# A change to a kernel

A Trainium2 kernel in raw Bass. Each change is traced through the code before it is run; then its result is given, and at the end why.

## The inputs

From the reference program:

~~~python
D_MODEL = 1024
BATCH = 1
SEQ = 512
DEPTH = 2
GRID_W = 64
CTX_LEN = 256
RMS_EPS = 1e-6
N_MOD = 6
SHORT_W = 3
HY_WIDTH = 512
HY_EMB = 33
HY_FF = 64
HY_FAST = 0.3
HY_SLOW = 1.5
HY_TARGET = 1e-2
HY_SHIFT = 0.05
ML_HEADS = 4
ML_HEAD_DIM = 128
ML_WIDTH = ML_HEADS * ML_HEAD_DIM
ML_CHUNK = 64
IN0_COLS = 3 * HY_WIDTH + 4 * ML_WIDTH + 4 * ML_HEADS
MLA_HEADS = 8
MLA_NOPE = 128
MLA_ROPE = 64
MLA_V = 128
MLA_Q_RANK = 384
MLA_KV_RANK = 256
MLA_SCALE = (MLA_NOPE + MLA_ROPE) ** -0.5
ROPE_AXIS = MLA_ROPE // 2
ROPE_BASE = 10000.0
Q_BLOCK = 128
D_FF = 2816
F32 = jnp.float32
DEPTH_2 = 1
HEAD_DIM = 64
N_Q_HEADS = 8
N_KV_HEADS = 2
GQA_GROUP = N_Q_HEADS // N_KV_HEADS
ATTN_W = N_Q_HEADS * HEAD_DIM
KV_W = N_KV_HEADS * HEAD_DIM
ROPE_THETA = 10000.0
SSD_HEAD_DIM = 64
SSD_HEADS = 8
SSD_W = SSD_HEADS * SSD_HEAD_DIM
SSD_GROUPS = 2
HEADS_PER_GROUP = SSD_HEADS // SSD_GROUPS
D_STATE = 64
D_CONV = 7
CONV_CH = SSD_W + 2 * SSD_GROUPS * D_STATE
CHUNK = 128
D_EXPERT = 512
def setup_inputs(seed=0):
    out = dict(first_inputs(seed))
    for name, value in second_inputs(seed + 1).items():
        if name != "x":
            out[name + "_2"] = value
    return out
def setup_inputs(seed=0):
    import zlib
    import numpy as np
    out = dict(_drawn_inputs(seed))
    spreads = {}
    factors = {'norm_mix_0': 4.984,
     'norm_ffn_0': 2.771,
     'hy_conv_b': 5.659,
     'hy_fb1': 8.0,
     'hy_fb2': 5.563,
     'hy_freq': 8.0,
     'ml_norm_g': 28.648,
     'ffn_conv_b_0': 4.866,
     'norm_mix_1': 8.0,
     'norm_ffn_1': 3.035,
     'mla_q_norm': 8.0,
     'mla_kv_norm': 4.447,
     'ffn_conv_b_1': 4.506,
     'b_gate_2': 3.68,
     'q_norm_w_2': 8.0,
     'k_norm_w_2': 8.0,
     'ssd_norm_w_2': 2.727,
     'b_router_group_2': 11.186,
     'b_router_expert_2': 23.15,
     'norm_ffn_w_2': 4.046}
    for name, (base, spread) in spreads.items():
        noise = np.random.default_rng([zlib.crc32(name.encode()), seed]).standard_normal(out[name].shape)
        drawn = base * np.exp(spread * noise) if base else spread * noise
        out[name] = jnp.asarray(drawn.astype(out[name].dtype))
    for name, factor in factors.items():
        out[name] = (out[name] * factor).astype(out[name].dtype)
    return out
~~~

## The kernel

This version passes the check below. Parts that the changes do not touch are left out, as marked.

~~~python
from contextlib import ExitStack, contextmanager
import math
import numpy as np
import concourse.bass as bass
from concourse import mybir
F32 = mybir.dt.float32
F32R = mybir.dt.float32r
U32 = mybir.dt.uint32
ACT = mybir.ActivationFunctionType
ALU = mybir.AluOpType
AX = mybir.AxisListType
P = 128
D = 1024
DT = D // P
CTX = 256
LAT = 512
# ... lines 17 to 19 left out
N_MOD = 6
# ... lines 21 to 25 left out
ML_W = 512
# ... lines 27 to 33 left out
GRID_W = 64
EPS = 1e-6
BANK = 512
# ... lines 37 to 41 left out
N_EXPERTS = 16
D_EXPERT = 512
ROWS = 64
# ... lines 45 to 55 left out
COL = {}
_at = 0
for _name, _n in VECTORS:
    COL[_name] = _at
    _at += _n
N_COLS = _at
CONSTS = [("ident", 128), ("ones64", 128), ("onecol", 127), ("s_le_t", 128), ("s_ge_t", 128),
          ("rot_gqa", 128), ("eps", 1), ("first", 4)]
CAT = {}
_at = 0
for _name, _n in CONSTS:
    CAT[_name] = _at
# ... lines 68 to 71 left out
H_LOW_AT = DT * T
H_HIGH_AT = 2 * DT * T
WORK_AT = 3 * DT * T
# ... lines 75 to 81 left out
        self.whole = k.plain(low_at, tiles, width)
# ... lines 83 to 85 left out
class Kernel:
    def __init__(self, nc, ctx, dram):
        self.nc, self.ctx, self.dram = nc, ctx, dram
        def sb(name, cols):
            return ctx.enter_context(nc.sbuf_tensor(name, [P, cols], F32))
# ... lines 91 to 95 left out
        self.arena, self.ring = self.words(WORK_AT, MEM), self.words(RING_AT, MEM)
        self.vec = sb("vec", N_COLS)
        self.cst = sb("cst", N_CONST)
        self.mod = sb("mod", N_MOD * DT * 2)[:, :].rearrange("p (n c) -> p n c", c=2)
        self.mod_next = sb("mod_next", N_MOD * DT * 2)[:, :].rearrange("p (n c) -> p n c", c=2)
        self.gain = sb("gain", 2 * DT * 2)[:, :].rearrange("p (a k c) -> p a k c", a=2, c=2)
        self.silu_c = sb("silu_c", DT * 2)[:, :].rearrange("p (k c) -> p k c", c=2)
        self.row = sb("row", T)
        self.made = sb("made", 48)
# ... lines 105 to 111 stand in the diff
        self.back_in = [ctx.enter_context(nc.semaphore(f"back_in{s}")) for s in range(8)]
        self.ps = ctx.enter_context(nc.psum_tensor("ps", [P, 8 * BANK], F32))
        self.n_stage, self.used, self.ahead = 0, 0, []
        self.sems = [[ctx.enter_context(nc.semaphore(f"{n}_{s}")) for s in range(66)] for n in ("even", "odd")]
# ... lines 116 to 118 left out
    def sem(self, name):
        self.used += 1
        return self.sems[self.n_stage % 2][self.used - 1]
# ... lines 122 to 131 left out
    def const(self, name, width=None, at=0):
        n = dict(CONSTS)[name] if width is None else width
        return self.cst[:, CAT[name] + at:CAT[name] + at + n]
    def bank(self, b, n=BANK, at=0):
        return self.ps[:, b * BANK + at:b * BANK + at + n]
    def pair(self, p):
        return self.ps[:, 2 * p * BANK + BANK - CTX:(2 * p + 2) * BANK]
    def words(self, a, b):
        (start, tensor), = [(start, tensor) for start, end, tensor in self.slabs if start <= a and b <= end]
        return tensor[:, a - start:b - start]
# ... lines 142 to 146 left out
    def plain(self, at, tiles, width):
        return self.words(at, at + tiles * width).rearrange("p (k t) -> p k t", t=width)
# ... lines 149 to 154 left out
        self.engine, self.sem, self.n, self.base = engine, sem, 0, 0
    def link(self, instruction):
        self.n += 1
        instruction.then_inc(self.sem, 1)
        self.engine.wait_ge(self.sem, self.base + self.n)
    def turn(self, i, per_turn):
        self.n, self.base = 0, i * per_turn
# ... lines 162 to 168 left out
        at = MEM - 3 * n * width
        self.at = at - WORK_AT
# ... lines 171 to 175 left out
        self.base = 0
# ... lines 177 to 183 left out
    def begin(self, sp, before=None):
# ... lines 185 to 188 left out
    def load(self, sp, begun=False):
# ... lines 190 to 203 left out
def keep_running(k, n=8, bank=7):
    for _ in range(n):
        k.nc.tensor.matmul(k.bank(bank, 2 * P), k.const("ident"), k.cst[:, 0:2 * P], start=True, stop=True)
# ... lines 207 to 224 left out
    for a, b, kind in spans:
# ... lines 226 to 238 left out
        at = kk * width + col
# ... lines 240 to 243 left out
class Norm:
# ... lines 245 to 249 left out
        self.root, self.inverse = k.made[:, 0:self.n], k.made[:, 8:8 + self.n]
# ... lines 251 to 285 left out
    def shift(self, act):
        k = self.k
        act.wait_ge(self.summed, 1)
        k.nc.scalar.activation(self.root, self.columns, ACT.Sqrt, bias=k.const("eps"), scale=1.0 / D).then_inc(self.rooted, 1)
        for kk in range(DT):
            act.wait_ge(self.scaled, kk + 1)
            for a, n in self.segs:
                c = 0 if a else 1
                whole = k.h[:, kk, a:a + n]
                last = k.nc.scalar.activation(whole, whole, ACT.Identity, scale=self.gain_of(kk, c),
                                              bias=self.shift_of(kk, c) if self.shift_of else 0.0)
# ... lines 297 to 306 left out
            k.nc.vector.tensor_scalar(self.diagonal[:, at:at + P], k.const("ident"), self.inverse[:, a:a + 1], None,
                                      ALU.mult).then_inc(self.drawn, 1)
# ... lines 309 to 320 left out
class Background:
# ... lines 322 to 339 left out
    def add(self, dve, p, q, vectors, landed, stepped, steps, eaten):
        for kk in range(DT):
# ... lines 342 to 347 left out
            for c in range(vectors):
# ... lines 349 to 351 left out
                else:
                    done = self.k.nc.vector.scalar_tensor_tensor(out=total, in0=tile, scalar=by, in1=total, op0=ALU.mult,
# ... lines 354 to 375 left out
    def finish(self, dve, mod):
        k, both = self.k, self.BOTH
        dve.wait_ge(self.lined, 2 + 8 * DT // self.UNITS)
        bias = k.vec[:, COL[f"ada_b_{self.layer}"]:COL[f"ada_b_{self.layer}"] + N_MOD * DT]
# ... lines 380 to 388 left out
        self.weighted = k.h
# ... lines 390 to 427 left out
        k.nc.scalar.activation(self.root, self.columns, ACT.Sqrt, bias=k.const("eps"), scale=1.0 / D).then_inc(self.rooted, 1)
        act.wait_ge(self.mean_made, 1)
        k.nc.scalar.activation(self.root, self.mean, ACT.Sqrt, bias=k.const("eps"), scale=1.0 / D).then_inc(self.second_rooted, 1)
# ... lines 431 to 437 left out
        k, V = self.k, self.k.nc.vector
        self.chain.engine = dve
        link = self.chain.link
# ... lines 441 to 447 left out
        for diagonal, inverse in ((self.diagonal, self.inverse), (self.first_diagonal, self.first_inverse)):
            for a in range(self.n):
                at = self.t0 + a * P
                V.tensor_scalar(diagonal[:, at:at + P], k.const("ident"), inverse[:, a:a + 1], None, ALU.mult).then_inc(self.drawn, 1)
# ... lines 452 to 468 left out
def latent_norms(k, x, norms):
    nc = k.nc
    k.stage()
    V = nc.vector
    squares = k.h_top
    names = ("squared", "added", "summed", "rooted", "inverted", "drawn", "spread_done", "scaled", "rounded")
    squared, added, summed, rooted, inverted, drawn, spread_done, scaled, rounded = (k.sem(n) for n in names)
# ... lines 476 to 481 left out
    sums, root, inverse = k.bank(7, columns), k.made[:, 0:columns], k.made[:, 16:16 + columns]
# ... lines 483 to 536 left out
                V.tensor_scalar(diagonal[:, a * P:(a + 1) * P], k.const("ident"), inverse[:, a:a + 1], None,
                                ALU.mult).then_inc(drawn, 1)
# ... lines 539 to 567 left out
def opening(k):
# ... lines 569 to 579 left out
    done, held, turned_rows, stepped, summed = (k.sem(w) for w in ("done", "held", "turned_rows", "stepped", "summed"))
    turned, kept, squared, added, closed = (k.sem(w) for w in ("turned", "kept", "squared", "added", "closed"))
    steps = 2 * DT
    with k.block() as block:
# ... lines 584 to 682 left out
        def _(dve):
# ... lines 684 to 711 left out
            bias = k.vec[:, COL["ada_b_0"]:COL["ada_b_0"] + n].unsqueeze(2).to_broadcast([P, n, 2])
# ... lines 713 to 732 left out
def project_conv(k, weights, dst, conv_w, conv_b, silu, taps=3, segs=SEGS, norm=None, then=None, also=(), begun=False):
# ... lines 734 to 740 left out
    middle, summed, extra = k.sem("middle"), k.sem("summed"), k.sem("extra")
# ... lines 742 to 936 left out
    at = WORK_AT + FFT * T
    inner = Pair(k, at, at + 2 * LAT, 2, LAT)
    product, rounded, cut, summed = [k.sem("product0"), k.sem("product1")], k.sem("rounded"), k.sem("cut"), k.sem("summed")
# ... lines 940 to 996 left out
def project_residual(k, weights, x_in, mod_index, segs, mod=None):
# ... lines 998 to 1003 left out
    with k.block() as block:
# ... lines 1005 to 1025 left out
        def _(dve):
# ... lines 1027 to 1029 left out
            def turn(i, last):
                for p in range(2):
# ... lines 1032 to 1035 left out
                    for a, w in segs:
                        x = k.x[:, n, a:a + w]
                        gate = 1.0 if mod_index is None else mod[:, bass.ds(n + mod_index * DT, 1), 0 if a else 1]
                        done = nc.vector.scalar_tensor_tensor(out=x, in0=k.pair(p)[:, a:a + w], scalar=gate, in1=x,
# ... lines 1040 to 1055 left out
        self.turned = [k.area(8 * T, 4, HY), k.area(8 * T + 4 * HY, 2, HY)]
# ... lines 1057 to 1060 left out
        self.before = [(self.tab[j], d["hy_dft_lat"][j]) for j in range(4)] + [
            (self.decay, d["hy_decay_lat"]), (self.decay_ctx, d["hy_decay_ctx"]),
            (self.fw1, d["hy_fw1"]), (self.fw2, d["hy_fw2"]), (self.fw3, d["hy_fw3"]),
            (self.z[:, CTX:T], d["hy_pos_lat"]), (self.z[:, 0:CTX], d["hy_pos_ctx"])]
# ... lines 1065 to 1067 left out
    V = nc.vector
# ... lines 1069 to 1078 left out
    at = {group: n for n, group in enumerate(groups)}
    of_act = [group[0] in ("turn", "forward") for group in groups]
    cleared = [(by_act if mine else by_dve, of_act[:n + 1].count(mine)) for n, mine in enumerate(of_act)]
    def bank(group, part=0, n=BANK):
        return k.bank(2 * (at[group] % 4) + part, n)
# ... lines 1084 to 1217 left out
def project_act(k, weights, dst, func, bias, segs, kt=DT, x=None, norm=None, then=None, also=(), first_norm=False):
# ... lines 1219 to 1221 left out
        kind, more = (NormOfNorm, (k.pair(3),)) if first_norm else (Norm, ())
# ... lines 1223 to 1295 left out
    at = MEM - 3 * kt * width if at is None else at
# ... lines 1297 to 1350 left out
        chain.link(nc.vector.scalar_tensor_tensor(out=acc, in0=acc, scalar=1.0 / n, in1=sq, op0=ALU.add, op1=ALU.mult))
    chain.link(nc.vector.scalar_tensor_tensor(out=acc, in0=acc, scalar=1.0, in1=e, op0=ALU.add, op1=ALU.mult))
# ... lines 1353 to 1365 left out
    at = 20 * T + 6 * 516
    states = [k.arena[:, at + b * 645:at + (b + 1) * 645].rearrange("p (n v) -> p n v", v=P + 1) for b in range(2)]
    at += 1296
    top, at = k.arena[0:ROWS, at:at + T], at + T
    line, at = k.arena[:, at:at + T], at + T
    borders, at = k.arena[0:ROWS, at:at + 12], at + 16
    spots, at = k.arena[0:ROWS, at:at + 96], at + 96
    kw, at = k.area(at, 3, T), at + 3 * T
    qe, at = k.area(at, 2, T), at + 2 * T
    weights, at = k.area(at, 2, T), at + 2 * T
    gate_w = Pair(k, WORK_AT + at - 2 * T + 128, WORK_AT + at - 2 * T + 256, 1, P)
    gate_raw = k.area(at - 2 * T, 1, P)[:, 0, :]
    probs, at = k.area(at, 2, T), at + 2 * T
    rel, at = Pair(k, WORK_AT + at, WORK_AT + at + T, 1, T), at + 2 * T
    fade, at = Pair(k, WORK_AT + at, WORK_AT + at + T, 1, T), at + 2 * T
    masks = [k.rounded_words(WORK_AT + at + d * P, WORK_AT + at + (d + 1) * P) for d in range(2)]
    ident = k.rounded_words(WORK_AT + at + 2 * P, WORK_AT + at + 3 * P)
    assert at + 3 * P <= MEM - WORK_AT
    h_tok = k.area(4 * T, 6, ML_W)
# ... lines 1385 to 1388 left out
    e, inv, sq, acc, logf, bias, k_scale, keep, floor, den = small
    raw = k.row[:, 480:576]
    ss, root = k.row[:, 576:600], k.row[:, 600:624]
# ... lines 1392 to 1399 left out
    summed = by_gate(k.bank(3, 48))
# ... lines 1401 to 1408 left out
        at = 8 * c + 4 * d + h
# ... lines 1410 to 1428 left out
     squared, rooted, scaled, turned, merged, cut, hy_low) = (k.sem(s) for s in names)
# ... lines 1430 to 1459 left out
                last = nc.tensor.transpose(k.bank(2, 16, 16 * c), line[0:16, c * P:(c + 1) * P], k.cst[0:16, CAT["ident"]:CAT["ident"] + 16])
# ... lines 1461 to 1484 left out
                nc.tensor.transpose(k.bank(1, ROWS, c * ROWS), top[:, c * P:(c + 1) * P], k.cst[0:ROWS, CAT["ident"]:CAT["ident"] + ROWS])
# ... lines 1486 to 1656 left out
            V.tensor_copy(ident, k.const("ident")).then_inc(masked, 1)
# ... lines 1658 to 1770 left out
    def __init__(self, probs, turned, score_banks, turn_banks, out_banks, ahead, idle_bank=None):
        self.probs, self.turned, self.idle_bank = probs, turned, idle_bank
# ... lines 1773 to 1782 left out
    probs, turned = rooms.probs, rooms.turned
    n_probs, n_scores, n_turns = len(probs), len(rooms.score_banks), len(rooms.turn_banks)
    names = ("scored", "peak", "raised", "normed", "t_done", "t_high", "t_kept", "o_done", "o_high", "o_kept")
    scored, peak, raised, normed, t_done, t_high, t_kept, o_done, o_high, o_kept = (k.sem(s) for s in names)
# ... lines 1787 to 1790 left out
        at = b * P % run
# ... lines 1792 to 1830 left out
                    nc.tensor.matmul(rooms.idle_bank[:, 0:2 * P], k.const("ident"), k.cst[:, 0:2 * P], start=True, stop=True)
# ... lines 1832 to 1835 left out
                    last = nc.tensor.transpose(turn_bank(u)[:, b * P:(b + 1) * P], probs_block(u, b), k.const("ident"))
# ... lines 1837 to 1956 left out
def rotate_split(k, parts, cos, sin, scratch, plain=()):
    nc = k.nc
    k.stage()
    partner, summed, rounded = k.sem("partner"), k.sem("summed"), k.sem("rounded")
# ... lines 1961 to 2002 left out
def mla(k, norm):
# ... lines 2004 to 2016 left out
    turned = [Pair(k, H_LOW_AT + b * 24 * P, H_LOW_AT + b * 24 * P + 12 * P, 6, 2 * P) for b in range(2)]
# ... lines 2018 to 2043 left out
def heads(k, x, gain_col, cos, sin, parts, plain, at):
# ... lines 2045 to 2053 left out
    root, inverse = (k.arena[0:n_heads, at + j * LAT:at + (j + 1) * LAT] for j in range(2))
# ... lines 2055 to 2188 left out
def state_space(k, xbc, z, raw, y_pair):
# ... lines 2190 to 2204 left out
    ident = k.rounded_words(at + 2 * P, at + 3 * P)
# ... lines 2206 to 2209 left out
    root = k.arena[:, 24064:24576]
# ... lines 2211 to 2223 left out
    def rows_of(h):
# ... lines 2225 to 2234 left out
    with k.block() as block:
        @block.tensor
        def _(pe):
# ... lines 2238 to 2257 left out
            every = k.const("onecol", 1, 63).to_broadcast([P, P])
# ... lines 2259 to 2378 left out
        def _(dve):
# ... lines 2380 to 2395 left out
            def grow(d):
                step = by_row(dt)[:, :, 8 * d:8 * d + 8].unsqueeze(3).to_broadcast([P, 4, 8, 64])
# ... lines 2398 to 2501 left out
def second_mixer(k, norm):
# ... lines 2503 to 2508 left out
    turned = [Pair(k, H_HIGH_AT + 4096 + b * 1024, H_LOW_AT + 4096 + b * 1024, 4, 2 * P) for b in range(2)]
# ... lines 2510 to 2538 left out
    merged = Pair(k, H_LOW_AT, H_HIGH_AT, DT, T)
    split(k, whole_tiles(merged, [k.h_top[:, n, CTX:T] for n in range(DT)], CTX))
    project_residual(k, "w_out_2", merged, None, SEG_LAT)
SLOTS = 128
OVER = 7
EXPERT_TILES = N_EXPERTS + OVER
UP_CHUNKS, DOWN_CHUNKS = 4, 2
# ... lines 2546 to 2552 stand in the diff
    def __init__(self, k):
        self.order = []
        for t in range(EXPERT_TILES + 1):
            if t < EXPERT_TILES:
# ... lines 2557 to 2576 left out
def chunk_row(e, c):
    if c < UP_CHUNKS:
        return c if e == 0 else 6 * e + ROW_STEP[c]
    return 94 + c - UP_CHUNKS if e == N_EXPERTS - 1 else 6 * e + ROW_STEP[c]
def experts(k, out):
    nc = k.nc
    k.stage()
# ... lines 2584 to 2590 stand in the diff
    at = ring.end
    gate = [k.words(at + b * D_EXPERT, at + (b + 1) * D_EXPERT) for b in range(2)]
    at += 2 * D_EXPERT
    inner = [Pair(k, at + b * 2 * D_EXPERT, at + b * 2 * D_EXPERT + D_EXPERT, 4, SLOTS) for b in range(2)]
    assert at + 4 * D_EXPERT <= MEM
    gain_rows, spots = (k.words(H_LOW_AT + 8192 + j * D, H_LOW_AT + 8192 + (j + 1) * D) for j in range(2))
    back = [k.plain(WORK_AT + j * 4 * D, 4, D) for j in range(2)]
    rooms = [k.words(at + 4 * D_EXPERT, MEM), k.row[:, SLOTS:T]]
    def room(*shape):
        n = int(np.prod(shape))
        i = 0 if n <= rooms[0].shape[1] else 1
        a, rooms[i] = rooms[i][:, 0:n], rooms[i][:, n:]
        assert a.shape[1] == n
        if len(shape) == 2:
            return a.rearrange("p (a b) -> p a b", b=shape[1])
        return a.rearrange("p (a g e) -> p a g e", g=shape[1], e=shape[2]) if len(shape) == 3 else a
    w = room(DT * 20)
    sum_sq, root = room(4), room(4)
    logits, g_top, g_exp, g_sum, g_hot = room(4, 20), room(4), room(4, 4), room(4), room(4, 4)
    mixed, fine, top1, hot1, rest, top2, hot2 = room(4, 4, 4), room(4, 4), room(4), room(4, 4), room(4, 4), room(4), room(4, 4)
    gap, p1, p2, rank, best = room(4), room(4), room(4), room(4, 4), room(4)
    pick1, pick2, picks, place, at1 = room(4, 4, 4), room(4, 4, 4), room(4, 4, 4), room(4, 16), room(4, 16)
# ... lines 2613 to 2638 stand in the diff
    def spread(a, shape=(P, 4, 4)):
        return a.unsqueeze(2).to_broadcast(list(shape))
    with k.block() as block:
# ... lines 2642 to 2649 stand in the diff
                sp.dma_start(ring.raw[c], k.dram["moe"][chunk_row(t, part)]).then_inc(ring.landed[c], 16)
# ... lines 2651 to 2665 stand in the diff
                sp.wait_ge(scattered[b], 16 * ((EXPERT_TILES + 1 - b) // 2))
            sp.wait_ge(ring.used, n_chunks)
            for a in range(4):
                for j in range(2):
                    row = j * LAT + a * P
                    sp.dma_start(back[j][:, a, :], k.y_rows[row:row + P, :]).then_inc(k.back_in[2 * a + j], 16)
            for a in range(4):
                sp.wait_ge(added, a + 1)
                sp.dma_start(out[a * P:(a + 1) * P, :], x_tok[:, a, :]).then_inc(delivered, 16)
            sp.wait_ge(delivered, 64)
        @block.gpsimd
        def _(pool):
            pool.iota(slot_from, [[SLOTS, 16]], base=-1, channel_multiplier=0, allow_small_or_imprecise_dtypes=True).then_inc(counted, 1)
# ... lines 2679 to 2703 stand in the diff
                    pool.wait_ge(seen_turned, 2 * t + 2)
                    gather(t + PICKED)
                pool.wait_ge(y_kept, 2 * t + 2)
                pool.indirect_dma_start(k.y_rows, bass.IndirectOffsetOnAxis(ap=to_row[:, t:t + 1], axis=0), y[t % 2], None,
                                        bounds_check=2 * LAT - 1, oob_is_err=False).then_inc(scattered[t % 2], 16)
        @block.tensor
        def _(pe):
            ident = k.const("ident")
            for a in range(4):
                for half in range(2):
                    for d in range(4):
                        last = nc.tensor.transpose(k.bank(2 * a + half, P, d * P),
# ... lines 2716 to 2753 stand in the diff
                n = 2 * t + half
                if n:
                    pe.wait_ge(seen_ready, n)
                for d in range(4):
                    at = (4 * half + d) * P
                    last = nc.tensor.transpose(k.bank(7, P, d * P), picked[t % PICKED][:, at:at + P], ident)
                last.then_inc(seen_turned, 1)
            def up(t, pair, c):
                pe.wait_ge(ring.ready, c + 2)
# ... lines 2763 to 2767 left out
                last.then_inc(ring.used, 2)
# ... lines 2769 to 2777 left out
            for t in range(EXPERT_TILES + 1):
# ... lines 2779 to 2796 left out
                if t < EXPERT_TILES:
                    pe.wait_ge(gated, t + 1)
                    if t:
                        pe.wait_ge(inner_ready, t)
# ... lines 2801 to 2804 left out
        def _(act):
            for a in range(4):
                act.wait_ge(turned, 2 * a + 2)
                nc.scalar.copy(x_tok[:, a, 512:1024], k.bank(2 * a + 1)).then_inc(tok_kept[1], 1)
            for h in range(2):
                act.wait_ge(tok_kept[h], 4)
            for a in range(4):
# ... lines 2812 to 2824 stand in the diff
                    if c >= ring.SPLIT:
                        act.wait_ge(ring.used, c - ring.SPLIT + 1)
                    nc.scalar.copy(ring.parts[:, c % ring.SPLIT, 0, :], ring.raw[c % ring.RAW]).then_inc(ring.rounded, 1)
            def seen_part(t, half):
                if t == EXPERT_TILES:
                    return
                act.wait_ge(seen_turned, 2 * t + half + 1)
                if t >= 2 and half == 0:
                    act.wait_ge(ring.used, ring.up_end(t - 2))
# ... lines 2834 to 2839 stand in the diff
            for t in range(EXPERT_TILES + 1):
                if t < EXPERT_TILES:
                    high(c, 2)
                    seen_part(t + 1, 0)
                    act.wait_ge(ring.used, ring.up_end(t))
# ... lines 2845 to 2854 left out
                if t > 0:
                    for half in range(DOWN_CHUNKS):
                        act.wait_ge(ring.used, ring.down_end(t - 1, half))
                        if t >= 3 and half == 0:
                            act.wait_ge(scattered[(t - 1) % 2], 16 * ((t - 1) // 2))
                        nc.scalar.copy(y[(t - 1) % 2][:, half * 512:(half + 1) * 512], k.bank(4 + half)).then_inc(y_kept, 1)
# ... lines 2861 to 2864 left out
                if t < EXPERT_TILES:
                    act.wait_ge(gate_turned, t + 1)
                    if t >= 2:
                        act.wait_ge(ring.used, ring.down_end(t - 2))
                    nc.scalar.copy(inner[t % 2].high[:, :, :], k.bank(6).rearrange("p (d s) -> p d s", s=SLOTS)).then_inc(inner_high, 1)
        @block.vector
# ... lines 2871 to 2901 stand in the diff
                link(V.tensor_tensor(rank, values, spread(top), ALU.is_equal))
                link(V.tensor_tensor(rank, rank, first, ALU.mult))
# ... lines 2904 to 2911 stand in the diff
            in_group = g_hot.unsqueeze(3).to_broadcast([P, 4, 4, 4])
            link(V.tensor_tensor(mixed, logits[:, :, 4:20].rearrange("p a (g e) -> p a g e", e=4), in_group, ALU.mult))
            link(V.tensor_reduce(fine, mixed.rearrange("p a g e -> p a e g"), AX.X, ALU.add))
            one_hot(hot1, fine, top1)
            link(V.scalar_tensor_tensor(out=rest, in0=hot1, scalar=-3.0e38, in1=fine, op0=ALU.mult, op1=ALU.add))
            one_hot(hot2, rest, top2)
            V.tensor_tensor(gap, top2, top1, ALU.subtract).then_inc(spaced, 1)
# ... lines 2919 to 2941 stand in the diff
            link(V.tensor_tensor(place, place, slot_from.unsqueeze(1).to_broadcast([P, 4, 16]), ALU.add))
# ... lines 2943 to 2967 stand in the diff
                for c in range(c, min(c + n, n_chunks)):
                    dve.wait_ge(ring.rounded, c + 1)
                    s = c % ring.SPLIT
                    V.tensor_tensor(ring.parts[:, s, 1, :], ring.raw[c % ring.RAW], ring.plain[:, s, 0, :],
                                    ALU.subtract).then_inc(ring.ready, 1)
            def seen_part(t, half):
# ... lines 2974 to 2977 left out
                V.tensor_tensor(seen[t % 2].low[:, part, :], k.bank(7).rearrange("p (d s) -> p d s", s=SLOTS),
                                seen[t % 2].high_plain[:, part, :], ALU.subtract).then_inc(seen_ready, 1)
            low(0, ring.SPLIT)
            for half in range(2):
# ... lines 2982 to 2987 stand in the diff
                    dve.wait_ge(silu_done, t + 1)
                    first = 2 * (t % 2) * BANK
                    g = gate[t % 2].rearrange("p (i n) -> p i n", n=P)
                    V.tensor_tensor(g, g, k.ps[:, first:first + 2 * BANK].rearrange("p (i h n) -> p i h n", h=2, n=P)[:, :, 1, :],
# ... lines 2992 to 3057 left out
def rope_tables():
    t = np.arange(LAT)
    axis = np.stack([t // GRID_W, t % GRID_W]).astype(np.float64)
# ... lines 3061 to 3082 left out
def hyena_tables(L):
# ... lines 3084 to 3088 left out
    pos = np.arange(L, dtype=np.float32)
# ... lines 3090 to 3096 left out
def lay_out(inp):
# ... lines 3098 to 3111 left out
    one = {
# ... lines 3113 to 3117 left out
        "b_router": np.tile(np.concatenate([a["b_router_group_2"][0], a["b_router_expert_2"][0]]), (P, 1)),
    }
    vec = np.zeros((P, N_COLS), np.float32)
# ... lines 3121 to 3178 left out
~~~

## The check

Each version is built for the chip and then run in the instruction-level simulator with its race detector on. The run must end, and the outputs must be finite and agree with the reference within bounds. A version can fail by a data race, a semaphore race, a deadlock, NaN or inf, wrong values, a read of memory that it has not written, or a refusal by the build. The simulator fills memory that was never written with NaN and refuses most reads of bytes that still belong to an earlier tile.

## Change 1, to the kernel above

~~~diff
--- before.py
+++ after.py
@@ -105,7 +105,6 @@
         self.whole = ctx.enter_context(nc.sbuf_tensor("whole", [P, 100], U32))
         self.h_rows = nc.dram_tensor("h_rows", (LAT, D), F32, kind="Internal").ap()
         self.y_rows = nc.dram_tensor("y_rows", (2 * LAT, D), F32, kind="Internal").ap()
-        self.slot_list = nc.dram_tensor("slot_list", ((N_EXPERTS + 7) * P, 1), F32, kind="Internal").ap()
         self.mod_landed = [ctx.enter_context(nc.semaphore(f"mod_landed{s}")) for s in range(2)]
         self.ahead_sems = [[[ctx.enter_context(nc.semaphore(f"{w}_ahead_{n}{s}")) for s in range(2)] for w in (
             "landed", "rounded", "ready")] for n in range(2)]
@@ -2546,7 +2545,7 @@
 CHUNK_WORDS = 2 * D
 ROW_STEP = (-2, 0, 2, 3, 5, 7)
 FIRST_STEP, FINAL_STEP = (2, 1, 0, 0, 0, 0), (0, 0, 0, 0, -1, -2)
-NO_TOKEN = 1.0e6
+NO_TOKEN = 4096.0
 PICKED = 4
 class ExpertRing:
     RAW, SPLIT = 6, 4
@@ -2584,7 +2583,6 @@
     ring = ExpertRing(k)
     n_chunks = len(ring.order)
     x_tok, h_tok = k.plain(H_LOW_AT, 4, D), k.plain(H_LOW_AT + 4096, 4, D)
-    h_turned = k.plain(H_LOW_AT + 8192, DT, LAT)
     y = [k.words(H_LOW_AT + 4096 + b * D, H_LOW_AT + 4096 + (b + 1) * D) for b in range(2)]
     picked = [k.words(a, a + D) for a in (X_AT, X_AT + D, H_LOW_AT + 10240, H_LOW_AT + 11264)]
     seen = [Pair(k, X_AT + 2 * D + b * 2 * D, X_AT + 3 * D + b * 2 * D, DT, SLOTS) for b in range(2)]
@@ -2613,26 +2611,30 @@
     counts, over, upto, jump, slots = room(16), room(16), room(16), room(16), room(8)
     late, which, is_first, is_final, rows_f = room(OVER, 16), room(OVER), room(OVER), room(OVER), room(OVER, 6)
     ids, off = room(EXPERT_TILES), room(EXPERT_TILES)
-    by_tile = k.row[0:EXPERT_TILES, 0:SLOTS]
-    slot_no, to_row, from_row, rows_of = (
-        k.whole[:, 0:8], k.whole[:, 8:8 + EXPERT_TILES], k.whole[:, 32:32 + EXPERT_TILES],
+    at_tile = [k.words(at + a * EXPERT_TILES * 8, at + (a + 1) * EXPERT_TILES * 8).rearrange("p (c i) -> p c i", i=EXPERT_TILES)
+               for a in range(2)]
+    at += 2 * EXPERT_TILES * 8
+    beyond = k.words(at, at + 8 * (EXPERT_TILES + 1)).rearrange("p (c i) -> p c i", i=EXPERT_TILES + 1)
+    at += 8 * (EXPERT_TILES + 1)
+    borders, pos_no = k.words(at, at + EXPERT_TILES + 1), k.words(at + EXPERT_TILES + 1, at + EXPERT_TILES + 1 + SLOTS)
+    at_pos = k.words(ring.end, ring.end + 8 * SLOTS).rearrange("p (c s) -> p c s", s=SLOTS)
+    tile_of, pos = room(8), room(8)
+    to_row, from_row, rows_of = (
+        k.whole[:, 8:8 + EXPERT_TILES], k.whole[:, 32:32 + EXPERT_TILES],
         k.whole[:, 56:56 + 6 * OVER].rearrange("p (o c) -> p o c", c=6))
     made = k.made
     slot_from, over_from, over_no, token_no = made[:, 0:16], made[:, 16:32], made[:, 32:40], made[:, 40:48]
-    slot_rows = k.slot_list.rearrange("(a s) b -> a (s b)", s=SLOTS)
-    cleared, counted, gained = k.sem("cleared"), k.sem("counted"), k.sem("gained")
-    names = ("asked", "filled", "turned", "squared", "rooted", "inverse", "normed", "stored", "back_turned",
-             "logit", "spaced", "raised", "chosen", "summed", "numbered", "spread_out", "listed", "list_turned",
-             "indexed")
-    (asked, filled, turned, squared, rooted, inverse, normed, stored, back_turned, logit, spaced, raised,
-     chosen, summed, numbered, spread_out, listed, list_turned, indexed) = (k.sem(s) for s in names)
+    counted, gained, weighted, mapped = k.sem("counted"), k.sem("gained"), k.sem("weighted"), k.sem("mapped")
+    names = ("asked", "turned", "squared", "rooted", "inverse", "normed", "stored", "logit", "spaced", "raised", "chosen",
+             "summed", "matched", "listed", "indexed")
+    (asked, turned, squared, rooted, inverse, normed, stored, logit, spaced, raised, chosen, summed, matched, listed,
+     indexed) = (k.sem(s) for s in names)
     names = ("seen_turned", "seen_high", "seen_ready", "silu_done", "gated", "gate_turned", "inner_high",
-             "inner_ready", "y_kept", "returned", "added", "delivered")
+             "inner_ready", "y_kept", "added", "delivered")
     (seen_turned, seen_high, seen_ready, silu_done, gated, gate_turned, inner_high, inner_ready, y_kept,
-     returned, added, delivered) = (k.sem(s) for s in names)
+     added, delivered) = (k.sem(s) for s in names)
     spotted, gain_spread = k.sem("spotted"), k.sem("gain_spread")
     tok_kept = [k.sem("tok_low"), k.sem("tok_high")]
-    back_kept = [k.sem("back_even"), k.sem("back_odd")]
     gathered = [k.sem(f"gathered{b}") for b in range(PICKED)]
     scattered = [k.sem(f"scattered{b}") for b in range(2)]
     emptied = k.sem("emptied")
@@ -2642,8 +2644,6 @@
         @block.sync
         def _(sp):
             sp.dma_start(w, k.dram["w_router"]).then_inc(asked, 16)
-            sp.wait_ge(cleared, 1)
-            sp.dma_start(slot_rows, by_tile).then_inc(filled, 16)
             early = ring.RAW
             for c in range(early):
                 t, part = ring.order[c]
@@ -2651,15 +2651,14 @@
             for a in range(4):
                 sp.wait_ge(normed, a + 1)
                 sp.dma_start(k.h_rows[a * P:(a + 1) * P, :], h_tok[:, a, :]).then_inc(stored, 16)
-            sp.wait_ge(spread_out, 16 * 8)
-            sp.dma_start(by_tile, slot_rows).then_inc(listed, 16)
-            sp.wait_ge(indexed, 1)
             for c in range(early, n_chunks):
                 t, part = ring.order[c]
                 sp.wait_ge(ring.ready, c - ring.RAW + 1)
                 if t < N_EXPERTS:
                     row = chunk_row(t, part)
                 else:
+                    if part == 0 and t == N_EXPERTS:
+                        sp.wait_ge(mapped, 1)
                     row = sp.value_load(rows_of[0:1, t - N_EXPERTS, part:part + 1], min_val=0, max_val=6 * N_EXPERTS - 1)
                 sp.dma_start(ring.raw[c % ring.RAW], k.dram["moe"][row]).then_inc(ring.landed[c % ring.RAW], 16)
             for b in range(2):
@@ -2679,25 +2678,22 @@
             pool.iota(over_from, [[-SLOTS, 16]], base=(N_EXPERTS - 1) * SLOTS, channel_multiplier=0,
                       allow_small_or_imprecise_dtypes=True).then_inc(counted, 1)
             pool.iota(over_no, [[1, 8]], base=0, channel_multiplier=0, allow_small_or_imprecise_dtypes=True).then_inc(counted, 1)
-            pool.iota(token_no, [[P, 8]], base=0, channel_multiplier=1, allow_small_or_imprecise_dtypes=True).then_inc(counted, 1)
-            pool.wait_ge(counted, 4)
-            pool.wait_ge(filled, 16)
-            pool.wait_ge(numbered, 1)
-            for c in range(8):
-                pool.indirect_dma_start(k.slot_list, bass.IndirectOffsetOnAxis(ap=slot_no[:, c:c + 1], axis=0),
-                                        token_no[:, c:c + 1], None).then_inc(spread_out, 16)
+            pool.iota(token_no, [[P, 8]], base=-int(NO_TOKEN), channel_multiplier=1, allow_small_or_imprecise_dtypes=True).then_inc(counted, 1)
+            pool.iota(borders, [[SLOTS, EXPERT_TILES + 1]], base=0, channel_multiplier=0, allow_small_or_imprecise_dtypes=True).then_inc(counted, 1)
+            pool.iota(pos_no, [[1, SLOTS]], base=-SLOTS, channel_multiplier=0, allow_small_or_imprecise_dtypes=True).then_inc(counted, 1)
+            for b in range(2, PICKED):
+                pool.memset(picked[b], 0.0).then_inc(emptied, 1)
+            pool.wait_ge(logit, 1)
+            for b in range(2):
+                pool.memset(picked[b], 0.0).then_inc(emptied, 1)
+            pool.wait_ge(emptied, PICKED)
             pool.wait_ge(indexed, 1)
             pool.wait_ge(stored, 64)
             def gather(t):
                 pool.indirect_dma_start(picked[t % PICKED], None, k.h_rows,
                                         bass.IndirectOffsetOnAxis(ap=from_row[:, t:t + 1], axis=0), bounds_check=LAT - 1,
                                         oob_is_err=False).then_inc(gathered[t % PICKED], 16)
-            for b in range(2):
-                gather(b)
-            for b in range(2, PICKED):
-                pool.memset(picked[b], 0.0).then_inc(emptied, 1)
-            pool.wait_ge(emptied, PICKED - 2)
-            for b in range(2, PICKED):
+            for b in range(PICKED):
                 gather(b)
             for t in range(EXPERT_TILES):
                 if t + PICKED < EXPERT_TILES:
@@ -2716,38 +2712,34 @@
                                                    k.x[:, 4 * half + d, CTX + a * P:CTX + (a + 1) * P], ident)
                     last.then_inc(turned, 1)
             every = k.const("onecol", 1, 63).to_broadcast([P, P])
+            pe.wait_ge(weighted, 1)
             pe.wait_ge(tok_kept[0], 2)
-            pe.wait_ge(tok_kept[1], 2)
+            for a in range(4):
+                for d in range(DT):
+                    last = nc.tensor.matmul(k.bank(2, 20, 20 * a), k.x[:, d, CTX + a * P:CTX + (a + 1) * P],
+                                            w[:, d * 20:(d + 1) * 20], start=d == 0, stop=d == DT - 1)
+            last.then_inc(logit, 1)
+            pe.wait_ge(tok_kept[1], 1)
             pe.wait_ge(spotted, 1)
             for half in range(2):
                 last = nc.tensor.matmul(k.bank(half), every, spots[:, half * 512:(half + 1) * 512], start=True, stop=True)
             last.then_inc(gain_spread, 1)
-            for a in range(4):
-                pe.wait_ge(normed, a + 1)
-                if a == 0:
-                    for h in range(2):
-                        pe.wait_ge(tok_kept[h], 4)
-                for d in range(DT):
-                    last = nc.tensor.transpose(k.bank(d, P, a * P), h_tok[:, a, d * P:(d + 1) * P], ident)
-            last.then_inc(back_turned, 1)
-            pe.wait_ge(asked, 16)
-            for a in range(4):
-                for d in range(DT):
-                    if a == 0:
-                        pe.wait_ge(back_kept[d % 2], d // 2 + 1)
-                    last = nc.tensor.matmul(k.bank(0, 20, 20 * a), h_turned[:, d, a * P:(a + 1) * P],
-                                            w[:, d * 20:(d + 1) * 20], start=d == 0, stop=d == DT - 1)
-            last.then_inc(logit, 1)
+            keep_running(k, 8, 7)
+            pe.wait_ge(tok_kept[0], 4)
             pe.wait_ge(chosen, 1)
-            flat = picks.rearrange("p a g e -> p a (g e)")
-            for a in range(5):
-                for b in range(min(a, 3) + 1):
-                    last = nc.tensor.matmul(k.bank(1, 16, 16 * a), k.const("s_le_t") if b == a else every, flat[:, b, :],
-                                            start=b == 0, stop=b == min(a, 3))
+            flat = picks.rearrange("p a g e -> p (a g e)")
+            nc.tensor.matmul(k.bank(6, 64, 64), every, flat, start=True, stop=True)
+            nc.tensor.matmul(k.bank(6, 64), k.const("s_le_t"), flat, start=True, stop=False, skip_group_check=True)
+            for a in range(1, 4):
+                last = nc.tensor.matmul(k.bank(6, 64 - 16 * a, 16 * a), every, flat[:, 0:64 - 16 * a], start=False, stop=a == 3,
+                                        skip_group_check=True)
             last.then_inc(summed, 1)
-            pe.wait_ge(listed, 16)
-            nc.tensor.transpose(k.bank(2, EXPERT_TILES), by_tile, k.cst[0:EXPERT_TILES, CAT["ident"]:CAT["ident"] + EXPERT_TILES]
-                                ).then_inc(list_turned, 1)
+            keep_running(k, 8, 7)
+            pe.wait_ge(matched, 1)
+            for c in range(8):
+                last = nc.tensor.matmul(k.bank(3, EXPERT_TILES), at_pos[:, c, :], at_tile[1][:, c, :], start=c == 0, stop=c == 7)
+            last.then_inc(listed, 1)
+            keep_running(k, 16, 7)
             def turn_seen(t, half):
                 if half == 0:
                     pe.wait_ge(gathered[t % PICKED], 16 * (t // PICKED + 1))
@@ -2812,13 +2804,6 @@
                 nc.scalar.activation(h_tok[:, a, :], x_tok[:, a, :], ACT.Square, accum_out=sum_sq[:, a:a + 1]).then_inc(squared, 1)
             act.wait_ge(squared, 4)
             nc.scalar.activation(root, sum_sq, ACT.Sqrt, bias=k.const("eps"), scale=1.0 / D).then_inc(rooted, 1)
-            act.wait_ge(back_turned, 1)
-            for d in range(0, DT, 2):
-                nc.scalar.copy(h_turned[:, d, :], k.bank(d)).then_inc(back_kept[0], 1)
-            act.wait_ge(spaced, 1)
-            nc.scalar.activation(g_exp, g_exp, ACT.Exp).then_inc(raised, 1)
-            act.wait_ge(spaced, 2)
-            nc.scalar.activation(gap, gap, ACT.Exp).then_inc(raised, 1)
             def high(c, n):
                 for c in range(c, min(c + n, n_chunks)):
                     act.wait_ge(ring.landed[c % ring.RAW], 16 * (c // ring.RAW + 1))
@@ -2834,6 +2819,9 @@
                 nc.scalar.copy(seen[t % 2].high[:, 4 * half:4 * half + 4, :],
                                k.bank(7).rearrange("p (d s) -> p d s", s=SLOTS)).then_inc(seen_high, 1)
             high(0, ring.SPLIT)
+            act.wait_ge(spaced, 2)
+            nc.scalar.activation(g_exp, g_exp, ACT.Exp).then_inc(raised, 1)
+            nc.scalar.activation(gap, gap, ACT.Exp).then_inc(raised, 1)
             for half in range(2):
                 seen_part(0, half)
             c = ring.SPLIT
@@ -2871,31 +2859,23 @@
         def _(dve):
             chain = Chain(dve, k.sem("chain"))
             V, link = nc.vector, chain.link
-            V.memset(by_tile, NO_TOKEN).then_inc(cleared, 1)
             for d in range(DT):
                 last = V.tensor_scalar(spots[:, d * P:(d + 1) * P], k.const("ident"), k.col("norm_ffn_w_2", d), None, ALU.mult)
             last.then_inc(spotted, 1)
+            dve.wait_ge(asked, 16)
+            by_part = w.rearrange("p (d n) -> p d n", n=20)
+            gains = k.vec[:, COL["norm_ffn_w_2"]:COL["norm_ffn_w_2"] + DT].unsqueeze(2).to_broadcast([P, DT, 20])
+            V.tensor_tensor(by_part, by_part, gains, ALU.mult).then_inc(weighted, 1)
             for a in range(4):
                 dve.wait_ge(turned, 2 * a + 1)
                 V.tensor_copy(x_tok[:, a, 0:512], k.bank(2 * a)).then_inc(tok_kept[0], 1)
-            for b in range(2):
-                V.memset(picked[b], 0.0).then_inc(returned, 1)
-            dve.wait_ge(gain_spread, 1)
-            V.tensor_copy(gain_rows, k.ps[:, 0:D]).then_inc(gained, 1)
-            dve.wait_ge(gained, 1)
             dve.wait_ge(rooted, 1)
             V.reciprocal(root, root).then_inc(inverse, 1)
             dve.wait_ge(inverse, 1)
-            for h in range(2):
-                dve.wait_ge(tok_kept[h], 4)
-            dve.wait_ge(squared, 4)
-            for a in range(4):
-                V.scalar_tensor_tensor(out=h_tok[:, a, :], in0=x_tok[:, a, :], scalar=root[:, a:a + 1], in1=gain_rows,
-                                       op0=ALU.mult, op1=ALU.mult).then_inc(normed, 1)
-            dve.wait_ge(normed, 4)
-            dve.wait_ge(back_turned, 1)
-            for d in range(1, DT, 2):
-                V.tensor_copy(h_turned[:, d, :], k.bank(d)).then_inc(back_kept[1], 1)
+            def normed_rows(a, n):
+                for a in range(a, a + n):
+                    V.scalar_tensor_tensor(out=h_tok[:, a, :], in0=x_tok[:, a, :], scalar=root[:, a:a + 1], in1=gain_rows,
+                                           op0=ALU.mult, op1=ALU.mult).then_inc(normed, 1)
             first = k.const("first").unsqueeze(1).to_broadcast([P, 4, 4])
             def one_hot(out, values, top):
                 link(V.tensor_reduce(top, values, AX.X, ALU.max))
@@ -2904,8 +2884,11 @@
                 link(V.tensor_reduce(best, rank, AX.X, ALU.max))
                 link(V.tensor_tensor(out, rank, spread(best), ALU.is_equal))
             dve.wait_ge(logit, 1)
-            bias = k.vec[:, COL["b_router"]:COL["b_router"] + 20].unsqueeze(1).to_broadcast([P, 4, 20])
-            link(V.tensor_tensor(logits, k.bank(0, 80).rearrange("p (a n) -> p a n", n=20), bias, ALU.add))
+            bias = k.vec[:, COL["b_router"]:COL["b_router"] + 20]
+            for a in range(4):
+                last = V.scalar_tensor_tensor(out=logits[:, a, :], in0=k.bank(2, 20, 20 * a), scalar=root[:, a:a + 1], in1=bias,
+                                              op0=ALU.mult, op1=ALU.add)
+                link(last)
             groups = logits[:, :, 0:4]
             one_hot(g_hot, groups, g_top)
             V.tensor_tensor(g_exp, groups, spread(g_top), ALU.subtract).then_inc(spaced, 1)
@@ -2919,23 +2902,30 @@
             link(V.tensor_tensor(pick1, in_group, hot1.unsqueeze(2).to_broadcast([P, 4, 4, 4]), ALU.mult))
             link(V.tensor_tensor(pick2, in_group, hot2.unsqueeze(2).to_broadcast([P, 4, 4, 4]), ALU.mult))
             V.tensor_tensor(picks, pick1, pick2, ALU.add).then_inc(chosen, 1)
-            dve.wait_ge(raised, 1)
-            link(V.tensor_reduce(g_sum, g_exp, AX.X, ALU.add))
-            dve.wait_ge(raised, 2)
-            link(V.tensor_scalar(p1, gap, 1.0, None, ALU.add))
-            link(V.tensor_tensor(p1, p1, g_sum, ALU.mult))
-            link(V.reciprocal(p1, p1))
-            link(V.tensor_tensor(p2, p1, gap, ALU.mult))
+            dve.wait_ge(gain_spread, 1)
+            V.tensor_copy(gain_rows, k.ps[:, 0:D]).then_inc(gained, 1)
+            dve.wait_ge(gained, 1)
+            for h in range(2):
+                dve.wait_ge(tok_kept[h], 4)
+            dve.wait_ge(squared, 4)
+            normed_rows(0, 2)
+            def shares():
+                dve.wait_ge(raised, 2)
+                link(V.tensor_reduce(g_sum, g_exp, AX.X, ALU.add))
+                link(V.tensor_scalar(p1, gap, 1.0, None, ALU.add))
+                link(V.tensor_tensor(p1, p1, g_sum, ALU.mult))
+                link(V.reciprocal(p1, p1))
+                link(V.tensor_tensor(p2, p1, gap, ALU.mult))
             dve.wait_ge(summed, 1)
-            dve.wait_ge(counted, 4)
-            link(V.tensor_copy(counts, k.bank(1, 16, 64)))
+            dve.wait_ge(counted, 6)
+            link(V.tensor_reduce(counts, k.bank(6, 64, 64).rearrange("p (a e) -> p e a", e=16), AX.X, ALU.add))
             link(V.tensor_scalar(over, counts, 1.0 * SLOTS, None, ALU.is_gt))
             for m in (2, 3):
                 link(V.scalar_tensor_tensor(out=over, in0=counts, scalar=1.0 * m * SLOTS, in1=over, op0=ALU.is_gt, op1=ALU.add))
             link(V.tensor_tensor_scan(upto, k.cst[:, ONE:ONE + 1].to_broadcast([P, 16]), over, 0.0, ALU.mult, ALU.add))
             link(V.tensor_tensor(jump, upto, over, ALU.subtract))
             link(V.scalar_tensor_tensor(out=jump, in0=jump, scalar=1.0 * SLOTS, in1=over_from, op0=ALU.mult, op1=ALU.add))
-            ranks = k.bank(1, 64).rearrange("p (a e) -> p a e", e=16)
+            ranks = k.bank(6, 64).rearrange("p (a e) -> p a e", e=16)
             link(V.scalar_tensor_tensor(out=place, in0=ranks, scalar=1.0 * SLOTS, in1=jump.unsqueeze(1).to_broadcast([P, 4, 16]),
                                         op0=ALU.is_gt, op1=ALU.mult))
             link(V.tensor_tensor(place, place, ranks, ALU.add))
@@ -2943,25 +2933,33 @@
             for j, pick in enumerate((pick1, pick2)):
                 link(V.tensor_tensor(at1, place, pick.rearrange("p a g e -> p a (g e)"), ALU.mult))
                 link(V.tensor_reduce(slots[:, 4 * j:4 * j + 4], at1, AX.X, ALU.add))
-            V.tensor_copy(slot_no, slots).then_inc(numbered, 1)
-            link(V.tensor_tensor(late, upto.unsqueeze(1).to_broadcast([P, OVER, 16]),
-                                 over_no[:, 0:OVER].unsqueeze(2).to_broadcast([P, OVER, 16]), ALU.is_le))
-            link(V.tensor_reduce(which, late, AX.X, ALU.add))
-            link(V.tensor_scalar(which, which, 1.0 * (N_EXPERTS - 1), None, ALU.min))
-            link(V.tensor_scalar(is_first, which, 0.0, None, ALU.is_equal))
-            link(V.tensor_scalar(is_final, which, 1.0 * (N_EXPERTS - 1), None, ALU.is_equal))
-            for c in range(6):
-                link(V.tensor_scalar(rows_f[:, :, c], which, 6.0, 1.0 * ROW_STEP[c], ALU.mult, ALU.add))
-                for step, case in ((FIRST_STEP[c], is_first), (FINAL_STEP[c], is_final)):
-                    if step:
-                        link(V.scalar_tensor_tensor(out=rows_f[:, :, c], in0=case, scalar=1.0 * step, in1=rows_f[:, :, c],
-                                                    op0=ALU.mult, op1=ALU.add))
-            link(V.tensor_copy(rows_of, rows_f))
-            dve.wait_ge(list_turned, 1)
-            link(V.tensor_copy(ids, k.bank(2, EXPERT_TILES)))
+            shape = [P, 8, EXPERT_TILES + 1]
+            link(V.tensor_tensor(beyond, slots.unsqueeze(2).to_broadcast(shape), borders.unsqueeze(1).to_broadcast(shape), ALU.is_ge))
+            link(V.tensor_reduce(tile_of, beyond, AX.X, ALU.add))
+            link(V.tensor_tensor(at_tile[0], beyond[:, :, 0:EXPERT_TILES], beyond[:, :, 1:EXPERT_TILES + 1], ALU.subtract))
+            link(V.scalar_tensor_tensor(out=pos, in0=tile_of, scalar=-1.0 * SLOTS, in1=slots, op0=ALU.mult, op1=ALU.add))
+            link(V.tensor_tensor(at_tile[1], at_tile[0], token_no.unsqueeze(2).to_broadcast([P, 8, EXPERT_TILES]), ALU.mult))
+            V.tensor_tensor(at_pos, pos.unsqueeze(2).to_broadcast([P, 8, SLOTS]),
+                            pos_no.unsqueeze(1).to_broadcast([P, 8, SLOTS]), ALU.is_equal).then_inc(matched, 1)
+            normed_rows(2, 2)
+            def map_tiles():
+                link(V.tensor_tensor(late, upto.unsqueeze(1).to_broadcast([P, OVER, 16]),
+                                     over_no[:, 0:OVER].unsqueeze(2).to_broadcast([P, OVER, 16]), ALU.is_le))
+                link(V.tensor_reduce(which, late, AX.X, ALU.add))
+                link(V.tensor_scalar(which, which, 1.0 * (N_EXPERTS - 1), None, ALU.min))
+                link(V.tensor_scalar(is_first, which, 0.0, None, ALU.is_equal))
+                link(V.tensor_scalar(is_final, which, 1.0 * (N_EXPERTS - 1), None, ALU.is_equal))
+                for c in range(6):
+                    link(V.tensor_scalar(rows_f[:, :, c], which, 6.0, 1.0 * ROW_STEP[c], ALU.mult, ALU.add))
+                    for step, case in ((FIRST_STEP[c], is_first), (FINAL_STEP[c], is_final)):
+                        if step:
+                            link(V.scalar_tensor_tensor(out=rows_f[:, :, c], in0=case, scalar=1.0 * step, in1=rows_f[:, :, c],
+                                                        op0=ALU.mult, op1=ALU.add))
+                V.tensor_copy(rows_of, rows_f).then_inc(mapped, 1)
+            dve.wait_ge(listed, 1)
+            link(V.tensor_scalar(ids, k.bank(3, EXPERT_TILES), NO_TOKEN, None, ALU.add))
             link(V.tensor_scalar(off, ids, 1.0 * LAT, -1.0 * LAT, ALU.is_ge, ALU.mult))
             link(V.tensor_tensor(off, off, ids, ALU.add))
-            dve.wait_ge(returned, 2)
             link(V.tensor_copy(to_row, ids))
             V.tensor_copy(from_row, off).then_inc(indexed, 1)
             def low(c, n):
@@ -2982,6 +2980,10 @@
                 seen_part(0, half)
             c = ring.SPLIT
             for t in range(EXPERT_TILES + 1):
+                if t == 2:
+                    map_tiles()
+                if t == 3:
+                    shares()
                 if t < EXPERT_TILES:
                     low(c, 2)
                     seen_part(t + 1, 0)
~~~

### Trace

1. Hunks in order.
- `slot_list` leaves DRAM; `NO_TOKEN` becomes 4096.0; `h_turned` goes.
- New views `at_tile`, `beyond`, `borders`, `pos_no` overlay `inner`; `at_pos` overlays `gate`; `tile_of`, `pos` come from `room`. Semaphores `weighted`, `mapped`, `matched` arrive; `filled`, `cleared`, `returned`, `back_kept`, `numbered` and others go.
- Sync: the slot-list DMAs and the `indexed` wait go; a `mapped` wait arrives.
- Pool: six iotas, four memsets, four gathers.
- PE: logits from `k.x` into bank 2, gains into banks 0 and 1, `keep_running` on bank 7, ranks in bank 6, list in bank 3.
- ACT: `h_turned` copies go; the Exps move after `high(0, ring.SPLIT)`.
- DVE: weights scaled by gains, logits scaled by `root`, one-hot slot mapping; `map_tiles` at t=2, `shares` at t=3.

2. Overlays. `at_tile` takes 2·23·8 = 368 words, `beyond` 8·24 = 192, `borders` 24, `pos_no` 128: 712 words inside the 2048 of `inner`. `at_pos` is 8·128 = 1024 words, exactly both `gate` buffers. `rooms` was formed before `at` moves, so it is not shifted. Does a gate or inner write meet a live read? PE reads `at_pos` and `at_tile[1]` before `listed`; the expert matmuls follow on PE, and ACT writes `inner` only after `act.wait_ge(gate_turned, t + 1)` and touches gate behind `ring.used`. The Trainium skill's TensorE page says matmuls complete in program order, so both are behind the reads. `room` grows by 16 words; the total rests on left-out sizes.

3. Slot arithmetic. `slot_from` is 128e − 1, so expert 2 with rank 1 gives slot 256. `borders` 0, 128, 256 are ≤ 256, so `tile_of` = 3; `beyond[2] − beyond[3]` = 1; `pos` = 256 − 384 = −128, matching `pos_no[0]` = −128. The list value is token − 4096, and adding `NO_TOKEN` restores the token. An empty place gives 4096: above 1023 for the scatter, and `off` = 3584, above 511 for the gather. Last token number: 7·128 + 127 = 1023, a valid row. The mapping is right.

4. Bank 6. The first matmul fills columns 64–127 and is complete. The second has `start=True` on columns 0–63, clearing the bank's bits but not its data. For a=1 the output is columns 16–63 from `flat[:, 0:48]`; for a=3, columns 48–63 from `flat[:, 0:16]`. Each token tile gains the totals of earlier tiles, which is the old rank. `counts` sums the four per-tile totals. PE waits `tok_kept[0]` at 4 first, covering the DVE copy of bank 6 (a=3). Closed.

5. Logits. `pe.wait_ge(weighted, 1)` follows DVE's `dve.wait_ge(asked, 16)`, so `w` is loaded and scaled. Bank 2 held the a=1, half 0 transposes; `tok_kept[0]` at 2 means DVE has copied banks 0 and 2. The root scaling commutes out of the sum, so root·(x·(g·w)) + bias is the same value. Closed.

6. Gains. Banks 0 and 1 are written after `tok_kept[0]` ≥ 2 (bank 0) and `pe.wait_ge(tok_kept[1], 1)`. ACT's first copy is `k.bank(2 * a + 1)` at a=0, bank 1. So banks 0 and 1 are free. The next line is `keep_running(k, 8, 7)`, which writes `k.bank(bank, 2 * P)`: columns 0–255 of bank 7, all partitions. Who read bank 7 last? PE's own transposes filled it for a=3, half=1; ACT drains it by `nc.scalar.copy(x_tok[:, a, 512:1024], k.bank(2 * a + 1)).then_inc(tok_kept[1], 1)` at a=3, which takes `tok_kept[1]` to 4.

7. Does another wait carry that fourth copy to PE? PE's waits before this point: `weighted` (DVE, after `asked` only), `tok_kept[0]` ≥ 2 (DVE, after `turned` ≥ 3), `tok_kept[1]` ≥ 1 (ACT's bank-1 copy only), `spotted` (DVE's first work). None follows ACT's copies of banks 3, 5 or 7. The stronger `pe.wait_ge(tok_kept[h], 4)` for both h stood in the removed `back_turned` block and left with it; what returns is `pe.wait_ge(tok_kept[0], 4)`, for DVE's half, and after the `keep_running`. Thus PE may overwrite columns 0–255 of bank 7 while ACT is still reading there, or before it reads. The PSUM page of the Trainium skill says the hardware neither stalls nor arbitrates such a pair and raises a collision.

8. Could engine order hide it? PE and ACT are separate streams. ACT has to finish four copies; PE has 32 small logit matmuls and two gain matmuls. That delay may be enough in time, but it is no ordering. The later `keep_running` calls are different: `chosen` follows DVE's use of `root`, hence `rooted`, which follows `squared` and ACT's `tok_kept` waits. Only the first call is open.

9. Pool. `picked[0]` and `picked[1]` overlay `k.x`; `pool.wait_ge(logit, 1)` puts their memsets after PE's last reads of x. `picked[2]` and `picked[3]` lie at H_LOW+10240 and +11264, clear of `gain_rows` and `spots` (8192–10239). Gathers wait `emptied` 4, `indexed`, `stored` 64. Closed.

10. Deadlock. ACT's `high(0, 4)` needs only landed chunks, and the six early loads no longer wait. Its `spaced` ≥ 2 comes from DVE before `chosen`. DVE needs `summed`, from PE after `chosen`; then `matched`, `listed`, `indexed`. `mapped` arrives at DVE t=2 while sync asks for it at tile 16, far later. `counted` reaches 6 from six iotas, matching its wait. No cycle appears; `shares` at t=3 needs `raised` 2, which ACT gives before its tile loop.

11. Weighing. Values, overlays and waits elsewhere close. The open access is the first `keep_running` on bank 7 against ACT's a=3 copy, unordered on every schedule because only `tok_kept[1]` ≥ 1 precedes it. A race report is forecast.

Verdict before the run: it fails with a data race (chance of passing: 8 in 100).

### Result

The version failed with a data race.

~~~text
PsumBankConflict: PSUM bank conflict (core 0): PE WRITE(ps) and the earlier Activation READ(ps) both use PSUM bank 7, partitions 0-31, and nothing orders them: the earlier instruction is Activation instruction #1164 and engine PE is only synchronized with Activation instructions through #1161.
Prior Instruction I-18730 : ACT TensorCopy wait:S[odd_14]>=8 out=[dt.float32@h_set+3584:[[12288, 128], [1, 512]]] in=[dt.float32@ps_set+3584:[[4096, 128], [1, 512]]]  update:S[odd_42]++1
Current Instruction I-16402 :  PE Matmult out=[dt.float32@ps_set+3584:[[4096, 128], [1, 256]]] in=[dt.float32@cst_set:[[772, 128], [1, 256]], dt.float32@cst_set:[[772, 128], [1, 128]]] start_tensor_calc=True stop_tensor_calc=True tile_size=(128, 128) tile_position=(0, 0) 
~~~

## Trying a fix

Step 6 found this fault. PE Matmult I-16402 writes 256 columns of bank 7 in the first `keep_running(k, 8, 7)`; Activation #1164, I-18730, is the `a = 3` copy, while `tok_kept[1]` at 1 covers only #1161. One repair is to make PE wait for all four copies.

~~~diff
--- before.py
+++ after.py
@@ -2725,4 +2725,5 @@
                 last = nc.tensor.matmul(k.bank(half), every, spots[:, half * 512:(half + 1) * 512], start=True, stop=True)
             last.then_inc(gain_spread, 1)
+            pe.wait_ge(tok_kept[1], 4)
             keep_running(k, 8, 7)
             pe.wait_ge(tok_kept[0], 4)
~~~

The wait at 4 puts the copy of bank 7 before every filler matmul, and the later calls inherit it. ACT needs only `turned`, which PE has already given, so no cycle arises, and `gain_spread` is still signalled earlier. Banks 3 and 6 have their own orderings through `matched` and `tok_kept[0]`. What remains is the risk of a later fault that this early stop hid, in the overlays or the new slot mapping; both were traced and appear sound. Chance of passing: 86 in 100.

The patched version passed the check.

The pass confirms that this wait was the missing order, and no second fault shows in the simulator; the patched version was not run on a chip. The patch cures the fault: ACT's `a = 3` copy out of bank 7 now precedes PE's first filler write. A wait at this place is not the only repair, though: the first `keep_running` call would also be ordered if it stood after `pe.wait_ge(chosen, 1)`. It gives up the overlap of those fillers with ACT's later copies and keeps the rest of the change. The later calls on bank 7 needed no wait of their own.

## Why change 1 failed

Two engines that touch one PSUM bank and quadrant must be ordered; the rule comes from the message and the Trainium skill's PSUM page. In the passing kernel `pe.wait_ge(tok_kept[h], 4)` for both h preceded PE's first reuse of bank 7. Here a filler that wrote before the copy would replace columns 0 to 255 of bank 7, and the copy would carry wrong values into `x_tok[:, 3, 512:768]`. Whether the two overlap in time on a chip was not tested.

The trace in hindsight. The forecast was right. Steps 6 and 7 decided it, and both hold.

Step 8's claim that the later bank 7 calls are ordered holds in the code through `chosen`, `rooted` and ACT's `tok_kept` waits; the patched version leaves those calls in place and passes, though its new wait now covers them as well. The pass also bears out in the simulator the readings of bank 6, the overlays and the other waits, since those lines are unchanged there. The room total in step 2 and the chunk order behind `mapped` in step 10 rested on left-out lines.

To carry over. When a change removes a block that waited for all of an engine's copies out of PSUM, check each new PE write, dummy matmuls included, against the engine and the count that drained that very bank.
